# A change to a kernel

A Trainium2 kernel in raw Bass. Each change is traced through the code before it is run; then its result is given, and at the end why.

## The inputs

From the reference program:

~~~python
D_MODEL = 1024
BATCH = 1
SEQ = 1024
DEPTH = 2
BRANCH_WIDTH = 512
N_BRANCHES = 3
NORM_EPS = 1e-6
RWKV_HEADS = 8
RWKV_HEAD_DIM = 64
RWKV_WIDTH = RWKV_HEADS * RWKV_HEAD_DIM
RWKV_DECAY_LORA = 64
RWKV_AAA_LORA = 64
RWKV_VRES_LORA = 32
RWKV_GN_EPS = 64e-5
RWKV_SHIFT_SIZES = (RWKV_WIDTH, RWKV_WIDTH, RWKV_WIDTH, RWKV_DECAY_LORA, RWKV_AAA_LORA)
RWKV_SHIFT_COLS = 3 * RWKV_WIDTH + RWKV_DECAY_LORA + RWKV_AAA_LORA
GMLP_WIDTH = 512
GMLP_GROUPS = 8
GMLP_GROUP_DIM = GMLP_WIDTH // GMLP_GROUPS
GMLP_CHUNK = 128
GMLP_LN_EPS = 1e-5
MLA_HEADS = 8
MLA_Q_LORA = 384
MLA_KV_LORA = 256
MLA_NOPE = 64
MLA_ROPE = 32
MLA_V = 64
MLA_WIDTH = MLA_HEADS * MLA_V
ROPE_THETA = 10000.0
ATTN_BLOCK = 128
IN_SEG_SIZES = (RWKV_SHIFT_COLS, RWKV_WIDTH,
                GMLP_WIDTH, GMLP_WIDTH, GMLP_WIDTH,
                MLA_Q_LORA, MLA_KV_LORA, MLA_ROPE, MLA_WIDTH,
                N_BRANCHES * D_MODEL)
IN_COLS = sum(IN_SEG_SIZES)
~~~

The reference program's inputs, by name, type and shape:

~~~text
x: float32 [1, 1024, 1024]
positions: int32 [1, 1024]
w_in: float32 [2, 1024, 7968]
pre_norm: float32 [2, 1024]
post_norm: float32 [2, 1024]
rwkv_mu: float32 [2, 1664]
rwkv_w0: float32 [2, 512]
rwkv_w_up: float32 [2, 64, 512]
rwkv_a0: float32 [2, 512]
rwkv_a_up: float32 [2, 64, 512]
rwkv_k_k: float32 [2, 512]
rwkv_k_a: float32 [2, 512]
rwkv_r_k: float32 [2, 8, 64]
rwkv_ln_w: float32 [2, 512]
rwkv_ln_b: float32 [2, 512]
rwkv_v0: float32 [1, 512]
rwkv_v_down: float32 [1, 1024, 32]
rwkv_v_up: float32 [1, 32, 512]
gmlp_ln_w: float32 [2, 512]
gmlp_ln_b: float32 [2, 512]
gmlp_w_s: float32 [2, 8, 128, 128]
gmlp_b_s: float32 [2, 8, 128]
mla_q_norm: float32 [2, 384]
mla_w_uq: float32 [2, 384, 768]
mla_kv_norm: float32 [2, 256]
mla_w_ukv: float32 [2, 256, 1024]
w_branch: float32 [2, 3, 512, 1024]
w_out: float32 [2, 1024, 1024]
~~~

## The kernel

This version passes the check below. Parts that the changes do not touch are left out, as marked.

~~~python
import math
from contextlib import ExitStack
import numpy as np
import concourse.bass as bass
from concourse import mybir
F32 = mybir.dt.float32
F32R = mybir.dt.float32r
I32 = mybir.dt.int32
ACT = mybir.ActivationFunctionType
ALU = mybir.AluOpType
AX = mybir.AxisListType
P = 128
D = 1024
KD = D // P
T = 1024
HALF = 512
L = 2
BW = 512
NBR = 3
CH = 128
NC = T // CH
HD = 64
NH = 8
NP = NH // 2
# ... lines 25 to 28 left out
NORM_EPS, GN_EPS, LN_EPS = 1e-6, 64e-5, 1e-5
# ... lines 30 to 36 left out
N_RW = 14
T_GU = N_RW
# ... lines 39 to 43 left out
PAR = {}
_at = 0
for _name, _n in (("pre", 8), ("post", 8), ("mu", N_RW), ("w0", 4), ("a0", 4), ("k_k", 4), ("k_a", 4),
                  ("r_k", 4), ("ln_w", 4), ("ln_b", 4), ("v0", 4), ("q_norm", 3), ("kv_norm", 2), ("flag", 1)):
    PAR[_name] = _at
# ... lines 49 to 52 left out
for _name, _n in (("ident", P), ("blocks", P), ("amask", 4 * P), ("unit", P), ("level", 6 * HD),
# ... lines 54 to 56 left out
N_CON = _at
# ... lines 58 to 61 left out
def two(ps, b0, rows=slice(0, P)):
    return ps[rows, b0:b0 + 2, :].rearrange("p b n -> p (b n)")
def row(t, j):
    return t[:, bass.ds(j, 1), :].rearrange("p o t -> p (o t)")
class Stream:
    def __init__(self, nc, g, ctx, tag, source, first, n, view=None):
        self.nc, self.g, self.source, self.first, self.n = nc, g, source, first, n
        if view is None:
            self.raw = ctx.enter_context(nc.sbuf_tensor(f"{tag}_raw", [P, 2, KD, P], F32))
            self.parts = ctx.enter_context(nc.sbuf_tensor(f"{tag}_parts", [P, 2, 2, KD, P], F32R))
        else:
            self.raw, self.parts = view
        self.loaded, self.rounded, self.split_done, self.done = (
            [g.sem(f"{tag}_{name}{u}") for u in range(2)] for name in ("loaded", "rounded", "split", "done"))
    def load(self, sp, i, u):
        sp.dma_start(self.raw[:, u], self.source[bass.ds(self.first + 2 * i + u, 1)].rearrange("o p k m -> p (o k) m"))\
            .then_inc(self.loaded[u], 16)
    def loads(self, sp):
# ... lines 80 to 90 stand in the diff
    def rounds(self, act, empty):
        for u in range(2):
            self.round(act, 0, u)
        self.more_rounds(act, empty)
    def more_rounds(self, act, empty):
        with act.Fori(0, self.n // 2 - 1) as i:
            for u in range(2):
                act.wait_ge(self.done[u], i + 1)
                empty(i, u)
                self.round(act, i + 1, u)
        for u in range(2):
            act.wait_ge(self.done[u], self.n // 2)
            empty(self.n // 2 - 1, u)
    def split(self, pool, i, u):
        pool.wait_ge(self.rounded[u], i + 1)
        self.nc.gpsimd.tensor_tensor(self.parts[:, u, 1], self.raw[:, u], self.parts[:, u, 0].bitcast(F32), ALU.subtract)\
# ... lines 107 to 111 left out
    def more_splits(self, pool):
        with pool.Fori(1, self.n // 2) as i:
            for u in range(2):
                self.split(pool, i, u)
    def products(self, k, u, rhs, banks):
        return products_of_parts(self.nc, k, lambda b: self.g.ps[:, banks[u] + b, :], lambda part: self.parts[:, u, part, k, :], rhs)
    def project(self, pe, rhs, banks, free, first=0):
        with pe.Fori(first, self.n // 2) as i:
            for u in range(2):
# ... lines 121 to 124 left out
                mm.then_inc(self.done[u], 1)
def products_of_parts(nc, k, out, weights, rhs):
    for w, x in ((0, 0), (0, 1), (1, 0)):
        for b in range(2):
            mm = nc.tensor.matmul(out(b), weights(w), rhs[:, x, k, b * HALF:(b + 1) * HALF],
                                  start=k == 0 and (w, x) == (0, 0), stop=k == KD - 1 and w == 1)
    return mm
def rwkv_project_phase(nc, g, l, h, mix):
    with ExitStack() as ctx:
        raw = g.y[:, 8:10, :].rearrange("p u (k m) -> p u k m", k=KD)
        parts = ctx.enter_context(nc.sbuf_tensor("rp_parts", [P, 2, 2, KD, P], F32R))
        w = Stream(nc, g, ctx, "rp", g.d_wt, l * N_WT, N_RW, (raw, parts))
        shifted = g.y[:, 4:8, :].rearrange("p a t -> p (a t)")[:, 0:2 * (T + 1)].rearrange("p (u t) -> p u t", u=2)
        diff = g.y[:, 0:2, :]
        x, x_rstd = g.y, g.y[:, 11, :]
        free, mixed = ([g.loop_sems(f"rp_{name}{u}")[0] for u in range(2)] for name in ("free", "mixed"))
        diffed = [g.sem(f"rp_diff{u}") for u in range(2)]
        par_loaded, zeroed, scaled, rounded, even_split, odd_split, spilled = g.sems(
            "par_loaded rp_zeroed h_scaled h_rounded h_even_split h_odd_split h_spilled")
        g.start()
        block = ctx.enter_context(nc.Block())
        @block.sync
        def _(sp):
            sp.dma_start(g.par[:, :], g.d_par[bass.ds(l, 1)].rearrange("o p n -> p (o n)")).then_inc(par_loaded, 16)
            for u in range(2):
# ... lines 150 to 158 stand in the diff
                w.split(pool, 0, u)
            for k in range(1, KD, 2):
                pool.wait_ge(rounded, k + 1)
                nc.gpsimd.tensor_tensor(h[:, 1, k, :], mix[:, k, :], h[:, 0, k, :].bitcast(F32), ALU.subtract).then_inc(odd_split, 1)
            w.more_splits(pool)
        @block.tensor
        def _(pe):
            for u in range(2):
                pe.wait_ge(w.split_done[u], 1)
            for k in range(KD):
                pe.wait_ge(odd_split if k % 2 else even_split, k // 2 + 1)
                for u in range(2):
                    mm = w.products(k, u, h, (0, 2))
                    if k == KD - 1:
                        mm.then_inc(w.done[u], 1)
            w.project(pe, h, (0, 2), free, 1)
        @block.scalar
        def _(act):
            for u in range(2):
                w.round(act, 0, u)
            for k in range(KD):
                act.wait_ge(scaled, k + 1)
                nc.scalar.activation(h[:, 0, k, :], mix[:, k, :], ACT.Copy).then_inc(rounded, 1)
            def empty(i, u):
                act.wait_ge(mixed[u], i + 1)
                act.wait_ge(zeroed, 1)
                nc.scalar.activation(shifted[:, u, 1:T + 1], two(g.ps, 2 * u), ACT.Copy).then_inc(free[u], 1)
            w.more_rounds(act, empty)
        @block.vector
        def _(dve):
            dve.wait_ge(par_loaded, 16)
            for k in range(KD):
                nc.vector.scalar_tensor_tensor(mix[:, k, :], x[:, k, :], g.pcol("pre", k), x_rstd, ALU.mult, ALU.mult).then_inc(scaled, 1)
                if k % 2:
                    dve.wait_ge(rounded, k)
                    nc.vector.tensor_tensor(h[:, 1, k - 1, :], mix[:, k - 1, :], h[:, 0, k - 1, :].bitcast(F32), ALU.subtract)\
                        .then_inc(even_split, 1)
            dve.wait_ge(scaled, KD)
            nc.vector.memset(shifted[:, :, 0:1], 0.0).then_inc(zeroed, 1)
            dve.wait_ge(zeroed, 1)
            with dve.Fori(0, N_RW // 2) as i:
                for u in range(2):
                    dve.wait_ge(free[u], i + 2)
                    nc.vector.tensor_tensor(diff[:, u, :], shifted[:, u, 0:T], shifted[:, u, 1:T + 1], ALU.subtract).then_inc(diffed[u], 1)
                    dve.wait_ge(diffed[u], i + 1)
                    nc.vector.scalar_tensor_tensor(row(mix, i * 2 + u), diff[:, u, :], g.par[:, bass.ds(i * 2 + (u + PAR["mu"]), 1)],
                                                   shifted[:, u, 1:T + 1], ALU.mult, ALU.add).then_inc(mixed[u], 1)
def rwkv_prepare_phase(nc, g, l, mix, ar, decay, v):
    with ExitStack() as ctx:
        def sb(name, *shape):
            return ctx.enter_context(nc.sbuf_tensor(name, [P, *shape], F32))
        up = sb("up", 2, 3, P)
        sg, csum, em = (sb(n, 2, NC, CH + 1) for n in ("sg", "csum", "em"))
        cm, ep = sg, csum
        a, vg, fk, rk = (sb(n, 2, T) for n in ("a_gate", "v_gate", "fk", "rk"))
# ... lines 214 to 223 stand in the diff
        both = range(2)
        def chunks(ap):
            return ap.rearrange("p (c t) -> p c t", c=NC)
        def pcol(name, j):
# ... lines 228 to 277 stand in the diff
                    act.wait_ge(s["kk_max"], i * 2 + u + 1)
                    nc.scalar.activation(rn[:, u, :], fk[:, u, :], ACT.Ln, scale=float(2 ** KK_SHIFT)).then_inc(s["rn_ln"], 1)
                for u in both:
                    act.wait_ge(s["rn_ln"], i * 2 + u + 1)
                    nc.scalar.activation(rn[:, u, :], rn[:, u, :], ACT.Exp, scale=-0.5, bias=g.eps(0.5 * KK_SHIFT * math.log(2.0)))\
                        .then_inc(s["rn_done"], 1)
                for u in both:
                    act.wait_ge(s["cm_done"], i * 2 + u + 1)
                    nc.scalar.activation(ep[:, u], cm[:, u], ACT.Exp, scale=-DECAY)
                    nc.scalar.activation(em[:, u], cm[:, u], ACT.Exp, scale=DECAY).then_inc(s["e_done"], 1)
        @block.gpsimd
        def _(pool):
# ... lines 290 to 296 stand in the diff
                    pool.wait_ge(s["vg_done"], i * 2 + u + 1)
# ... lines 298 to 308 stand in the diff
                    nc.vector.tensor_scalar(fk[:, u, :], two(ps, 6), 1e-24, None, ALU.max).then_inc(s["kk_max"], 1)
                for u in both:
                    dve.wait_ge(s["sg_done"], i * 2 + u + 1)
                    nc.vector.tensor_tensor_scan(csum[:, u].rearrange("p c t -> p (c t)"), g.con("restart"),
                                                 sg[:, u].rearrange("p c t -> p (c t)"), 0.0, ALU.mult, ALU.add).then_inc(s["csum_done"], 1)
                for u in both:
                    dve.wait_ge(s["csum_done"], i * 2 + u + 1)
                    nc.vector.tensor_tensor(cm[:, u], csum[:, u], bc(csum[:, u, :, CH // 2:CH // 2 + 1], P, NC, CH + 1), ALU.subtract)\
                        .then_inc(s["cm_done"], 1)
                for u in both:
                    dve.wait_ge(s["a_done"], i * 2 + u + 1)
                    dve.wait_ge(s["rn_ln"], i * 2 + u + 1)
                    nc.vector.tensor_scalar(fk[:, u, :], a[:, u, :], 1.0, pcol("k_a", i * 2 + u), ALU.subtract, ALU.mult).then_inc(s["f_done"], 1)
                for u in both:
                    dve.wait_ge(s["f_done"], i * 2 + u + 1)
                    dve.wait_ge(s["kk_raw"], i * 2 + u + 1)
                    k = row(mix, i * 2 + (u + 4))
                    nc.vector.scalar_tensor_tensor(k, fk[:, u, :], 1.0, k, ALU.add, ALU.mult).then_inc(s["k_done"], 1)
                for u in both:
                    dve.wait_ge(s["vgated"], i * 2 + u + 1)
                    nc.vector.scalar_tensor_tensor(row(v, i * 2 + u), vg[:, u, :], g.pcol("flag", 0), row(mix, i * 2 + (u + 8)), ALU.mult, ALU.add)\
                        .then_inc(s["v_done"], 1)
                for u in both:
                    dve.wait_ge(s["k_done"], i * 2 + u + 1)
                    dve.wait_ge(s["v_done"], i * 2 + u + 1)
                    nc.vector.scalar_tensor_tensor(rk[:, u, :], row(mix, i * 2 + u), pcol("r_k", i * 2 + u), row(mix, i * 2 + (u + 4)),
                                                   ALU.mult, ALU.mult).then_inc(s["rk_done"], 1)
                for u in both:
# ... lines 337 to 346 stand in the diff
                for u in both:
                    dve.wait_ge(s["b_done"], i * 2 + u + 1)
                    dve.wait_ge(s["ar_done"], i * 2 + u + 1)
                    dve.wait_ge(s["rk_done"], i * 2 + u + 1)
                    nc.vector.tensor_tensor(chunks(row(mix, i * 2 + u)), em[:, u, :, 1:CH + 1], chunks(a[:, u, :]), ALU.mult)
                    k = row(mix, i * 2 + (u + 4))
# ... lines 353 to 359 stand in the diff
            return ctx.enter_context(nc.sbuf_tensor(name, [P, *shape], F32))
        bp, kp = sb("b_padded", NP, 2, CH), sb("k_padded", NP, 2, CH)
        a_in, v_in = sb("a_in", NP, CH), sb("v_in", NP, CH)
        am = g.y[:, 0:NP, :].rearrange("p j t -> p (j t)").rearrange("p (h x t) -> p h x t", h=NH, x=4)
        ab, xi = (mix[:, n, :].rearrange("p (h t) -> p h t", h=NH) for n in (12, 13))
        gi = sb("inverse", NH, CH)
        zm = sb("z_masked", NH, CH // 2)
        bkt, vt = sb("bk_tokens", 2, NP, 2, HD), sb("v_tokens", NH, HD)
        bt, kt = (bkt[:, n, :, :, :].rearrange("p j o i -> p (j o) i") for n in range(2))
        ws, us = sb("w_in_sbuf", NH, HD), sb("u_in_sbuf", NH, HD)
        st, st2, sbd = sb("state", NP, HD), sb("state_sum", NP, HD), sb("state_diag", NP, 2, HD)
        ps = g.ps
# ... lines 372 to 374 left out
        s = dict(zip(names, g.loop_sems(*["rc_" + n for n in names])))
        zeroed, padded, copied = g.sems("rc_zeroed rc_padded rc_v_copied")
        g.start()
        block = ctx.enter_context(nc.Block())
        bf, kf = mix[:, 0:NP, :], mix[:, NP:2 * NP, :]
        yf = bf
        def tokens(c):
            return bass.ds(c * CH, CH)
        def n_rows(lev):
            return CH if lev < 6 else HD
        def odd(ap, n):
            return ap.rearrange("p h (b two n) -> p h b two n", two=2, n=n)[:, :, :, 1, :]
        @block.sync
        def _(sp):
            sp.wait_ge(g.v_stored, l * 16 + 32)
            sp.sem_inc(copied, 1)
        @block.gpsimd
        def _(pool):
# ... lines 393 to 395 left out
            with pool.Fori(0, NC) as c:
                pool.wait_ge(s["a_staged"], c + 1)
                pool.wait_ge(s["a_made"], c * NH + 1)
                for half in range(2):
                    rows = slice(half * HD, half * HD + HD)
# ... lines 401 to 407 left out
                nc.gpsimd.tensor_copy(a_in[:, :, :], ar[:, :, bass.ds(c, 1), 0, :].rearrange("p j o t -> p j (o t)")).then_inc(s["a_staged"], 1)
        @block.tensor
        def _(pe):
            ident = g.con("ident")
            with pe.Fori(0, NC) as c:
# ... lines 413 to 418 left out
                for odd_head in range(2):
                    rows = slice(odd_head * HD, odd_head * HD + HD)
                    for n, src in enumerate((bp, kp)):
                        for j in range(NP):
                            cols = slice((n * NP + j) * HD, (n * NP + j + 1) * HD)
# ... lines 424 to 535 left out
        def _(dve):
            nc.vector.memset(st[:, :, :], 0.0).then_inc(zeroed, 1)
            nc.vector.memset(decay[:, :, NC - 1:NC], 0.0).then_inc(zeroed, 1)
            nc.vector.memset(sbd[:, :, :, :], 0.0).then_inc(zeroed, 1)
            dve.wait_ge(zeroed, 3)
            amask = g.con("amask")
            with dve.Fori(0, NC) as c:
                for q in range(2):
                    heads = slice(4 * q, 4 * q + 4)
# ... lines 545 to 551 left out
                    nc.vector.tensor_tensor(gi[:, heads, :], am[:, heads, 0, :], bc(g.con("unit").unsqueeze(1), P, 4, CH), ALU.mult)\
                        .then_inc(s["unit_done"], 1)
                    dve.wait_ge(s["unit_done"], c * 2 + q + 2)
                    nc.vector.tensor_tensor(gi[:, heads, :], gi[:, heads, :], bc(g.con("ident").unsqueeze(1), P, 4, CH), ALU.add)\
                        .then_inc(s["g_ready"], 1)
                def mask_z(lev, q):
                    mask = g.con("level")[:, (lev - 1) * HD:lev * HD]
                    dve.wait_ge(s["z_made"], c * 12 + 2 * (lev - 1) + q + 2)
                    nc.vector.tensor_tensor(zm[:, 4 * q:4 * q + 4, :], ps[:, q, 0:4 * HD].rearrange("p (h n) -> p h n", h=4),
                                            bc(mask.unsqueeze(1), P, 4, HD), ALU.mult).then_inc(s["z_masked"], 1)
                def add_dg(lev, q):
# ... lines 563 to 565 left out
                    nc.vector.tensor_tensor(to, ps[0:n_rows(lev), 2 + q, 0:4 * HD].rearrange("p (h b n) -> p h b n", h=4, n=n), to, ALU.add)\
# ... lines 567 to 570 left out
                        add_dg(lev - 1, 1)
                    add_dg(lev, 0)
                    mask_z(lev, 1)
                add_dg(6, 1)
                dve.wait_ge(s["s_made"], c + 2)
                dve.wait_ge(s["state_ready"], c + 1)
                nc.vector.tensor_tensor(st2[:, :, :], ps[:, 1, 0:NP * HD].rearrange("p (j i) -> p j i", j=NP), st[:, :, :], ALU.add)\
                    .then_inc(s["s_added"], 1)
                dve.wait_ge(s["s_added"], c + 2)
                nc.vector.tensor_tensor(st[:, :, :], st2[:, :, :], bc(decay[:, :, bass.ds(c, 1)], P, NP, HD), ALU.mult).then_inc(s["s_scaled"], 1)
                dve.wait_ge(s["s_scaled"], c + 2)
                nc.vector.tensor_copy(sbd[0:HD, :, 0, :], st[0:HD, :, :])
# ... lines 583 to 592 stand in the diff
        @block.sync
        def _(sp):
            sp.dma_start(h[:, :, :, :].bitcast(F32), g.d_h).then_inc(h_loaded, 16)
# ... lines 596 to 633 stand in the diff
            return ctx.enter_context(nc.sbuf_tensor(name, [P, *shape], F32))
        w = Stream(nc, g, ctx, "gu", g.d_wt, l * N_WT + T_GU, 4)
        wgv = sb("gv_raw", 2, BW)
        wgv_parts = ctx.enter_context(nc.sbuf_tensor("gv_parts", [P, 2, KD, BW], F32R))
        gv = g.y[:, 8:12, :].rearrange("p a t -> p (a t)").rearrange("p (c n) -> p c n", c=NC)
        ln, ws, bs = sb("gmlp_ln", 2, BW), sb("mixing", NH, CH), sb("mixing_bias", NP, CH)
        stats, mv, rstd, t = sb("stats", NC, 6), sb("mean_var", NC, 2), sb("gv_rstd", NC), sb("mixed_v", 2, NP * CH)
        ps = g.ps
        free = [g.loop_sems(f"gu_free{u}")[0] for u in range(2)]
        gv_loaded = [g.sem(f"gv_loaded{u}") for u in range(2)]
        (gv_rounded, gv_split, ln_loaded, ws_loaded, bs_loaded, ws_masked, gv_made, gelued, stat, aggregated, logged, rooted, normed, scaled,
         shifted, mixed, biased, gated) = g.sems("gv_rounded gv_split ln_loaded ws_loaded bs_loaded ws_masked gv_made gelued stat aggregated "
                                                 "logged rooted normed scaled shifted mixed biased gated")
# ... lines 647 to 649 left out
        def _(sp):
            for k in range(KD):
                if k >= 2:
                    sp.wait_ge(gv_split, k - 1)
                sp.dma_start(wgv[:, k % 2, :], g.d_wgv[bass.ds(l, 1), :, k, :].rearrange("o p m -> p (o m)")).then_inc(gv_loaded[k % 2], 16)
            sp.dma_start(ln[:, :, :], g.d_gln[bass.ds(l, 1)].rearrange("o p a n -> p (o a) n")).then_inc(ln_loaded, 16)
            sp.dma_start(ws[:, :, :], g.d_ws[bass.ds(l, 1)].rearrange("o p h t -> p (o h) t")).then_inc(ws_loaded, 16)
            sp.dma_start(bs[:, :, :], g.d_bs[bass.ds(l, 1)].rearrange("o p j t -> p (o j) t")).then_inc(bs_loaded, 16)
            w.loads(sp)
# ... lines 659 to 688 left out
        def _(act):
# ... lines 690 to 697 left out
            def empty(i, u):
                nc.scalar.activation(row(g.y, i * 2 + (u + 4)), two(ps, 2 * u), ACT.Gelu).then_inc(free[u], 1)
            act.wait_ge(aggregated, NC)
            nc.scalar.activation(rstd[:, :], mv[:, :, 1], ACT.Ln, bias=g.eps(LN_EPS)).then_inc(logged, 1)
            act.wait_ge(logged, 1)
            nc.scalar.activation(rstd[:, :], rstd[:, :], ACT.Exp, scale=-0.5).then_inc(rooted, 1)
# ... lines 704 to 711 left out
        def _(dve):
# ... lines 713 to 721 left out
            dve.wait_ge(rooted, 1)
            for c in range(NC):
                nc.vector.tensor_scalar(gv[:, c, :], gv[:, c, :], mv[:, c, 0:1], rstd[:, c:c + 1], ALU.subtract, ALU.mult).then_inc(normed, 1)
            dve.wait_ge(ln_loaded, 16)
            for c in range(NC):
                dve.wait_ge(normed, c + 1)
                nc.vector.tensor_tensor(gv[:, c, :], gv[:, c, :], ln[:, 0, :], ALU.mult).then_inc(scaled, 1)
            for c in range(NC):
                dve.wait_ge(scaled, c + 1)
                nc.vector.tensor_tensor(gv[:, c, :], gv[:, c, :], ln[:, 1, :], ALU.add).then_inc(shifted, 1)
# ... lines 732 to 734 left out
            for c in range(NC):
# ... lines 736 to 738 left out
                nc.vector.tensor_tensor(t[:, c % 2, :], ps[:, 4 + c % 2, :], bs[:, :, :].rearrange("p j t -> p (j t)"), ALU.add).then_inc(biased, 1)
# ... lines 740 to 742 left out
def latent_phase(nc, g, l, h, lat, kr):
    with ExitStack() as ctx:
        def sb(name, *shape):
            return ctx.enter_context(nc.sbuf_tensor(name, [P, *shape], F32))
        w = Stream(nc, g, ctx, "la", g.d_wt, l * N_WT + T_LAT, N_LAT)
        sq, rstd, turned = sb("lat_sq", 2, T), sb("lat_rstd", 2, T), sb("turned", T)
        acc = g.y[:, 8:10, :]
        ps = g.ps
        free = [g.loop_sems(f"la_free{u}")[0] for u in range(2)]
        squared, used = ([g.loop_sems(f"la_{n}{u}")[0] for u in range(2)] for n in ("squared", "used"))
        summed, logged, rooted, rot = g.sems("la_summed la_logged la_rooted la_rot")
# ... lines 754 to 771 left out
        def _(act):
# ... lines 773 to 777 left out
            for n, width in ((0, Q_LORA), (1, KV_LORA)):
                act.wait_ge(summed, n + 1)
                nc.scalar.activation(rstd[:, n, :], ps[:, 4 + 2 * n:6 + 2 * n, :].rearrange("p b n -> p (b n)"), ACT.Ln,
                                     scale=1.0 / width, bias=g.eps(NORM_EPS)).then_inc(logged, 1)
# ... lines 782 to 805 left out
def attention_phase(nc, g, l, lat, kr):
    with ExitStack() as ctx:
        def sb(name, *shape):
            return ctx.enter_context(nc.sbuf_tensor(name, [P, *shape], F32))
# ... lines 810 to 815 left out
        ps = g.ps
# ... lines 817 to 918 left out
        def two(b0, rows):
            return ps[rows, b0:b0 + 2, :].rearrange("p b n -> p (b n)")
# ... lines 921 to 944 left out
        def _(dve):
            with dve.Fori(0, NP) as j:
# ... lines 947 to 953 left out
                def rowmax(m):
                    u, c = divmod(m, NC)
                    both = ps[:, 4 + 2 * (m % 2):6 + 2 * (m % 2), :].rearrange("p b n -> p (b n)")
# ... lines 957 to 987 left out
def gate_phase(nc, g, l, h):
    with ExitStack() as ctx:
# ... lines 990 to 1006 left out
        def _(act):
            def empty(i, u):
                act.wait_ge(free[u], i + 1)
                nc.scalar.activation(sig[:, u, :], two(g.ps, 2 * u), ACT.Sigmoid).then_inc(sig_ready[u], 1)
            w.rounds(act, empty)
        @block.vector
        def _(dve):
            with dve.Fori(0, N_GATE // 2) as i:
                for u in range(2):
                    y = row(g.y, i * 2 + u)
                    dve.wait_ge(sig_ready[u], i + 2)
                    nc.vector.tensor_tensor(t[:, u, :], two(g.ps, 2 * u), sig[:, u, :], ALU.mult).then_inc(free[u], 1)
                    dve.wait_ge(free[u], i + 2)
                    nc.vector.tensor_tensor(y, y, t[:, u, :], ALU.mult).then_inc(gated[u], 1)
def merge_phase(nc, g, l, h, mixed):
    with ExitStack() as ctx:
        raw = ctx.enter_context(nc.sbuf_tensor("merge_raw", [P, 2, KD, P], F32))
        parts = ctx.enter_context(nc.sbuf_tensor("merge_parts", [P, 2, 2, KD, P], F32R))
# ... lines 1025 to 1029 left out
        s = dict(zip(names, g.loop_sems(*["me_" + n for n in names])))
# ... lines 1031 to 1051 left out
        def _(pe):
            with pe.Fori(0, KD // 2) as i:
                for m in range(UN):
                    b0 = 4 * (m % 2)
# ... lines 1056 to 1061 left out
                    for k in range(4):
                        for b in range(2):
                            mm = nc.tensor.matmul(g.ps[:, b0 + 2 + b, :], branch[:, m % 2, k, :],
                                                  g.y[:, 4 * (m % NBR) + k, b * HALF:(b + 1) * HALF], start=k == 0, stop=k == 3)
                    mm.then_inc(s["made"], 1)
        @block.scalar
        def _(act):
            with act.Fori(0, KD // 2) as i:
                for m in range(UN):
                    act.wait_ge(loaded[m % 2], i * 48 + 16 * (m // 2) + 16)
                    act.wait_ge(s["gate_made"], i * UN + max(m, 1))
                    nc.scalar.activation(parts[:, m % 2, 0], raw[:, m % 2], ACT.Copy).then_inc(s["rounded"], 1)
# ... lines 1074 to 1077 left out
                    nc.scalar.activation(sig[:, (m - 1) % 2, :], two(g.ps, 4 * ((m - 1) % 2)), ACT.Sigmoid).then_inc(s["sig"], 1)
                act.wait_ge(s["gate_made"], i * UN + UN + 1)
                act.wait_ge(s["term"], i * UN + UN - 1)
                nc.scalar.activation(sig[:, 1, :], two(g.ps, 4), ACT.Sigmoid).then_inc(s["sig"], 1)
        @block.vector
        def _(dve):
            with dve.Fori(0, KD // 2) as i:
                for m in range(UN):
                    d, n = divmod(m, NBR)
                    out = row(mixed, i * 2 + d)
                    dve.wait_ge(s["sig"], i * UN + m + 2)
                    dve.wait_ge(s["made"], i * UN + m + 2)
                    if n == 0:
                        nc.vector.tensor_tensor(out, two(g.ps, 4 * (m % 2) + 2), sig[:, m % 2, :], ALU.mult).then_inc(s["term"], 1)
                    else:
                        nc.vector.tensor_tensor(t[:, n - 1, :], two(g.ps, 4 * (m % 2) + 2), sig[:, m % 2, :], ALU.mult).then_inc(s["term"], 1)
# ... lines 1094 to 1096 left out
                        nc.vector.tensor_tensor(out, out, t[:, n - 1, :], ALU.add).then_inc(s["added"], 1)
def out_phase(nc, g, l, h, mixed):
    with ExitStack() as ctx:
        w = Stream(nc, g, ctx, "ou", g.d_wo, l * KD, KD)
        acc, rstd = (ctx.enter_context(nc.sbuf_tensor(n, [P, T], F32)) for n in ("o_acc", "o_rstd"))
        sq = ctx.enter_context(nc.sbuf_tensor("o_sq", [P, 2, T], F32))
        x, o = g.y, mixed
        free = [g.loop_sems(f"ou_free{u}")[0] for u in range(2)]
        x_loaded, summed, logged, rooted, scaled, updated, stored, m_rounded, m_split, x_squared, x_summed = g.sems(
            "ou_x_loaded ou_summed ou_logged ou_rooted ou_scaled ou_updated ou_stored ou_m_rounded ou_m_split x_squared x_summed")
        squared, added = g.loop_sems("ou_squared", "ou_added")
        late_updated = g.sem("ou_late_updated")
        g.start()
        block = ctx.enter_context(nc.Block())
        on_pool = (1, 4, 6)
        update = {}
        for k in range(KD):
            sem = late_updated if k in on_pool else updated
# ... lines 1115 to 1122 stand in the diff
                sp.dma_start(g.d_out[:, k, :], x[:, k, :]).then_inc(stored, 16)
            sp.wait_ge(stored, 16 * KD)
        @block.gpsimd
        def _(pool):
            w.splits(pool)
            pool.wait_ge(x_loaded, 16)
            for k in on_pool:
                pool.wait_ge(scaled, k + 2)
                nc.gpsimd.tensor_tensor(x[:, k, :], x[:, k, :], o[:, k, :], ALU.add).then_inc(late_updated, 1)
        @block.tensor
        def _(pe):
            for u in range(2):
                pe.wait_ge(w.split_done[u], 1)
            for k in range(KD):
                pe.wait_ge(m_split, k + 1)
                for u in range(2):
                    mm = w.products(k, u, h, (0, 2))
                    if k == KD - 1:
                        mm.then_inc(w.done[u], 1)
            w.project(pe, h, (0, 2), free, 1)
            pe.wait_ge(added, KD + 1)
            for b in range(2):
                mm = nc.tensor.matmul(g.ps[:, 4 + b, :], g.ones[:, :], acc[:, b * HALF:(b + 1) * HALF], start=True, stop=True)
            mm.then_inc(summed, 1)
            sum_of_squares(nc, g, pe, sq, x_squared, x_summed)
        @block.scalar
        def _(act):
# ... lines 1150 to 1154 left out
            def empty(i, u):
                act.wait_ge(added, i * 2 + (u + 1))
                nc.scalar.activation(sq[:, 0, :], two(g.ps, 2 * u), ACT.Square).then_inc(squared, 1)
                nc.scalar.activation(row(o, i * 2 + u), two(g.ps, 2 * u), ACT.Copy).then_inc(free[u], 1)
            w.more_rounds(act, empty)
            act.wait_ge(summed, 1)
            nc.scalar.activation(rstd[:, :], two(g.ps, 4), ACT.Ln, scale=1.0 / D, bias=g.eps(NORM_EPS)).then_inc(logged, 1)
            act.wait_ge(logged, 1)
            nc.scalar.activation(rstd[:, :], rstd[:, :], ACT.Exp, scale=-0.5).then_inc(rooted, 1)
            for k in range(KD):
                act.wait_ge(*update[k])
                square(nc, g, act, sq, x, k, x_squared, x_summed)
            inverse_rms(nc, g, act, logged, 1, x_summed)
        @block.vector
        def _(dve):
            nc.vector.memset(acc[:, :], 0.0).then_inc(scaled, 1)
# ... lines 1171 to 1173 left out
            dve.wait_ge(scaled, 1)
            with dve.Fori(0, KD) as i:
                dve.wait_ge(squared, i + 2)
                dve.wait_ge(added, i + 1)
                nc.vector.tensor_tensor(acc[:, :], acc[:, :], sq[:, 0, :], ALU.add).then_inc(added, 1)
            dve.wait_ge(rooted, 1)
            dve.wait_ge(x_loaded, 16)
            for k in range(KD):
                nc.vector.scalar_tensor_tensor(o[:, k, :], o[:, k, :], g.pcol("post", k), rstd[:, :], ALU.mult, ALU.mult).then_inc(scaled, 1)
                if k not in on_pool:
                    dve.wait_ge(scaled, k + 2)
                    nc.vector.tensor_tensor(x[:, k, :], x[:, k, :], o[:, k, :], ALU.add).then_inc(updated, 1)
def square(nc, g, act, sq, x, k, squared, summed):
    if k >= 2:
        act.wait_ge(summed, k - 1)
    nc.scalar.activation(sq[:, k % 2, :], x[:, k, :], ACT.Square).then_inc(squared, 1)
def sum_of_squares(nc, g, pe, sq, squared, summed):
    for k in range(KD):
        pe.wait_ge(squared, k + 1)
# ... lines 1193 to 1195 left out
def inverse_rms(nc, g, act, logged, done, summed):
    act.wait_ge(summed, KD)
    nc.scalar.activation(g.y[:, 11, :], two(g.ps, 6), ACT.Ln, scale=1.0 / D, bias=g.eps(NORM_EPS)).then_inc(logged, 1)
    act.wait_ge(logged, done + 1)
    nc.scalar.activation(g.y[:, 11, :], g.y[:, 11, :], ACT.Exp, scale=-0.5)
def setup_phase(nc, g):
# ... lines 1202 to 1205 left out
    with ExitStack() as ctx:
        pos = ctx.enter_context(nc.sbuf_tensor("pos", [P, T], I32))
        ang, turns, rest = (ctx.enter_context(nc.sbuf_tensor(n, [P, T], F32)) for n in ("ang", "turns", "rest"))
        sq = ctx.enter_context(nc.sbuf_tensor("x_sq", [P, 2, T], F32))
        con_loaded, pos_loaded, x_copied, filled, step, zeroed, folded, roped, squared, summed, logged = g.sems(
            "con pos x_copied filled step zeroed folded roped squared summed logged")
        x_loaded = [g.sem(f"x_loaded{q}") for q in range(4)]
        zeros = ctx.enter_context(nc.sbuf_tensor("zeros", [P, NP, T], F32))
# ... lines 1214 to 1217 left out
        def _(sp):
# ... lines 1219 to 1222 left out
            sp.wait_ge(zeroed, 1)
            sp.dma_start(g.d_v, zeros[:, :, :]).then_inc(g.v_stored, 16)
# ... lines 1225 to 1235 left out
        def _(dve):
            nc.vector.memset(g.ones[:, :], 1.0).then_inc(filled, 1)
            nc.vector.memset(zeros[:, :, :], 0.0).then_inc(zeroed, 1)
# ... lines 1239 to 1265 left out
def build(nc, d_x, d_pos, d_con, d_par, d_wt, d_up, d_wgv, d_gln, d_ws, d_bs, d_whead, d_wv, d_wg, d_wb, d_wo, d_out):
# ... lines 1267 to 1269 left out
    g.d_h = nc.dram_tensor("h_parts", (P, 2, KD, T), F32).ap()
    g.d_v = nc.dram_tensor("v_first", (P, NP, T), F32).ap()
    g.small_values = [NORM_EPS, GN_EPS, LN_EPS, 0.5 * KK_SHIFT * math.log(2.0)]
    with ExitStack() as ctx:
        def sb(name, *shape):
            return ctx.enter_context(nc.sbuf_tensor(name, [P, *shape], F32))
        g.y = sb("y", NBR * NP, T)
        g.consts, g.ones, g.rope, g.par = sb("consts", N_CON), sb("ones", P), sb("rope", T), sb("par", N_PAR)
        g.small = sb("small", len(g.small_values))
        g.ps = ctx.enter_context(nc.psum_tensor("ps", [P, 8, HALF], F32))
        g.con = lambda name: g.consts[:, CON[name][0]:CON[name][0] + CON[name][1]]
        g.pcol = lambda name, k: g.par[:, PAR[name] + k:PAR[name] + k + 1]
        g.eps = lambda value: g.small[:, g.small_values.index(value):g.small_values.index(value) + 1]
# ... lines 1283 to 1289 left out
        g.sems = lambda names: [sem(n) for n in names.split()]
        def loop_sems(*names):
            got = [sem(n) for n in names]
            started.extend(got)
            return got
# ... lines 1295 to 1302 left out
        g.loop_sems, g.start = loop_sems, start
        setup_phase(nc, g)
        with nc.Fori(0, L) as l:
            with ExitStack() as rw:
                mix = rw.enter_context(nc.sbuf_tensor("mix", [P, N_RW, T], F32))
                ar = g.y[:, NP:NBR * NP, :].rearrange("p j t -> p (j t)").rearrange("p (j c x t) -> p j c x t", j=NP, c=NC, x=2)
                with nc.sbuf_tensor("h_first", [P, 2, KD, T], F32R, side="right") as h:
# ... lines 1310 to 1329 left out
def constants():
    con = np.zeros((P, N_CON), np.float32)
# ... lines 1332 to 1339 left out
    for lev in range(1, 7):
        n = 1 << lev
        cols = np.arange(P).reshape(-1, 2, n)[:, 1, :].reshape(1, -1)
# ... lines 1343 to 1357 left out
def lay_out(x, positions, w_in, pre_norm, post_norm, rwkv_mu, rwkv_w0, rwkv_w_up, rwkv_a0, rwkv_a_up, rwkv_k_k, rwkv_k_a, rwkv_r_k,
# ... lines 1359 to 1361 left out
    par, wt, up, wgv, gln, ws, bs, whead, wv, wg, wb, wo = ([] for _ in range(12))
    for l in range(L):
# ... lines 1364 to 1366 left out
        par.append(np.concatenate([columns(a) for a in (
            pre_norm[l], post_norm[l], np.concatenate([rwkv_mu[l], z(P)]), rwkv_w0[l], rwkv_a0[l], rwkv_k_k[l], rwkv_k_a[l],
            rwkv_r_k[l].reshape(-1), rwkv_ln_w[l], rwkv_ln_b[l], v0, mla_q_norm[l], mla_kv_norm[l],
            np.full(P, 1.0 if l else 0.0, np.float32))], 1))
# ... lines 1371 to 1378 left out
        for j in range(NP):
            cols = slice(j * P, (j + 1) * P)
# ... lines 1381 to 1416 left out
~~~

## The check

Each version is built for the chip and then run in the instruction-level simulator with its race detector on. The run must end, and the outputs must be finite and agree with the reference within bounds. A version can fail by a data race, a semaphore race, a deadlock, NaN or inf, wrong values, a read of memory that it has not written, or a refusal by the build. The simulator fills memory that was never written with NaN and refuses most reads of bytes that still belong to an earlier tile.

## Change 1, to the kernel above

~~~diff
--- before.py
+++ after.py
@@ -80,11 +80,13 @@
         for u in range(2):
             self.load(sp, 0, u)
         self.more_loads(sp)
-    def more_loads(self, sp):
+    def more_loads(self, sp, between=None):
         with sp.Fori(1, self.n // 2) as i:
             for u in range(2):
                 sp.wait_ge(self.split_done[u], i)
                 self.load(sp, i, u)
+            if between:
+                between(i)
     def round(self, act, i, u):
         act.wait_ge(self.loaded[u], i * 16 + 16)
         self.nc.scalar.activation(self.parts[:, u, 0], self.raw[:, u], ACT.Copy).then_inc(self.rounded[u], 1)
@@ -150,9 +152,12 @@
                 w.load(sp, 0, u)
             sp.wait_ge(even_split, KD // 2)
             sp.wait_ge(odd_split, KD // 2)
-            sp.dma_start(g.d_h, h[:, :, :, :].bitcast(F32)).then_inc(spilled, 16)
-            w.more_loads(sp)
-            sp.wait_ge(spilled, 16)
+            def spill(k):
+                sp.dma_start(g.d_h[:, :, bass.ds(k, 1), :], h[:, :, bass.ds(k, 1), :].bitcast(F32)).then_inc(spilled, 16)
+            w.more_loads(sp, lambda i: spill(i - 1))
+            for k in range(N_RW // 2 - 1, KD):
+                spill(k)
+            sp.wait_ge(spilled, 16 * KD)
         @block.gpsimd
         def _(pool):
             for u in range(2):
@@ -214,10 +219,12 @@
         kk, sq = g.y[:, 0:2, :], g.y[:, 2:4, :]
         rn = sq
         ps = g.ps
-        names = ("up_loaded", "tanhed", "z_ready", "sg_done", "csum_done", "cm_done", "e_done", "a_done", "vg_done", "vdiff",
-                 "vgated", "v_done", "kk_raw", "sq_done", "kk_sum", "kk_max", "rn_ln", "rn_done", "kk_done", "f_done",
-                 "k_done", "rk_done", "rk_sum", "step_done", "zeroed", "b_done", "ar_done", "v_loaded")
+        names = ("tanhed", "zw_ready", "zv_ready", "sg_done", "csum_done", "cm_done", "e_done", "a_done", "vg_done", "vdiff",
+                 "vgated", "v_done", "kk_raw", "sq_done", "kk_sum", "kk_max", "rn_ln", "rn_done", "f_done",
+                 "k_done", "rk_done", "rk_sum", "zeroed", "b_done", "ar_done", "v_loaded")
         s = dict(zip(names, g.sems(" ".join("pp_" + n for n in names))))
+        s["step_done"], s["kk_done"] = g.loop_sems("pp_step_done", "pp_kk_done")
+        s["first_done"], = g.loop_sems("pp_first_done")
         up_loaded = [g.sem(f"pp_up{u}") for u in range(2)]
         g.start()
         block = ctx.enter_context(nc.Block())
@@ -228,50 +235,62 @@
             return g.par[:, bass.ds(j + PAR[name], 1)]
         @block.sync
         def _(sp):
-            sp.dma_start(v[:, :, :], g.d_v).then_inc(s["v_loaded"], 16)
-            with sp.Fori(0, NP // 2) as i:
-                for u in both:
-                    sp.wait_ge(s["step_done"], i * 2 + 1)
+            for i in range(NP // 2):
+                for u in both:
+                    if i:
+                        sp.wait_ge(s["zv_ready"], i * 2 + u - 1)
                     sp.dma_start(up[:, u], g.d_up[bass.ds(l * NP + 2 * i + u, 1)].rearrange("o p a m -> p (o a) m")).then_inc(up_loaded[u], 16)
-            sp.wait_ge(s["step_done"], NP + 1)
+                if i == 0:
+                    sp.dma_start(v[:, :, :], g.d_v).then_inc(s["v_loaded"], 16)
+            sp.wait_ge(s["step_done"], NP // 2 + 1)
             sp.dma_start(g.d_v, v[:, :, :]).then_inc(g.v_stored, 16)
         @block.tensor
         def _(pe):
             pe.wait_ge(s["tanhed"], 1)
             with pe.Fori(0, NP // 2) as i:
-                for u in both:
-                    if u:
-                        pe.wait_ge(s["sg_done"], i * 2 + 1)
-                        pe.wait_ge(s["vg_done"], i * 2 + 1)
-                    pe.wait_ge(up_loaded[u], i * 16 + 16)
+                def project_up(u, parts):
+                    for n in parts:
+                        for b in range(2):
+                            mm = nc.tensor.matmul(ps[:, 2 * n + b, :], up[:, u, n, :], mix[:, 13 if n == 2 else 12, b * HALF:(b + 1) * HALF],
+                                                  start=True, stop=True)
+                    return mm
+                def head_sums(b0, src):
                     for b in range(2):
-                        cols = slice(b * HALF, (b + 1) * HALF)
-                        for n in range(3):
-                            mm = nc.tensor.matmul(ps[:, 2 * n + b, :], up[:, u, n, :], mix[:, 13 if n == 2 else 12, cols], start=True, stop=True)
-                    mm.then_inc(s["z_ready"], 1)
+                        mm = nc.tensor.matmul(ps[:, b0 + b, :], g.con("blocks"), src[:, b * HALF:(b + 1) * HALF], start=True, stop=True)
+                    return mm
                 for u in both:
                     pe.wait_ge(s["sq_done"], i * 2 + u + 1)
                     if u:
                         pe.wait_ge(s["kk_max"], i * 2 + 1)
-                    for b in range(2):
-                        mm = nc.tensor.matmul(ps[:, 6 + b, :], g.con("blocks"), sq[:, u, b * HALF:(b + 1) * HALF], start=True, stop=True)
-                    mm.then_inc(s["kk_sum"], 1)
+                    else:
+                        pe.wait_ge(s["first_done"], i + 1)
+                    head_sums(6, sq[:, u, :]).then_inc(s["kk_sum"], 1)
+                    pe.wait_ge(up_loaded[u], i * 16 + 16)
+                    if u:
+                        pe.wait_ge(s["sg_done"], i * 2 + 1)
+                    project_up(u, (0,)).then_inc(s["zw_ready"], 1)
+                    if u:
+                        pe.wait_ge(s["vg_done"], i * 2 + 1)
+                    else:
+                        pe.wait_ge(s["step_done"], i + 1)
+                    project_up(u, (1, 2)).then_inc(s["zv_ready"], 1)
                 for u in both:
                     pe.wait_ge(s["rk_done"], i * 2 + u + 1)
-                    for b in range(2):
-                        mm = nc.tensor.matmul(ps[:, 2 * u + b, :], g.con("blocks"), rk[:, u, b * HALF:(b + 1) * HALF], start=True, stop=True)
-                    mm.then_inc(s["rk_sum"], 1)
+                    pe.wait_ge(s["vg_done" if u else "kk_max"], i * 2 + 2)
+                    head_sums(4 if u else 6, rk[:, u, :]).then_inc(s["rk_sum"], 1)
         @block.scalar
         def _(act):
             nc.scalar.activation(mix[0:W_LORA, 12, :], mix[0:W_LORA, 12, :], ACT.Tanh).then_inc(s["tanhed"], 1)
             with act.Fori(0, NP // 2) as i:
                 for u in both:
-                    act.wait_ge(s["step_done"], i * 2 + 1)
+                    act.wait_ge(s["kk_done"], i * 2 + u + 1)
                     nc.scalar.activation(sq[:, u, :], row(mix, i * 2 + (u + 4)), ACT.Square, scale=pcol("k_k", i * 2 + u)).then_inc(s["sq_done"], 1)
                 for u in both:
-                    act.wait_ge(s["z_ready"], i * 2 + u + 1)
+                    act.wait_ge(s["zw_ready"], i * 2 + u + 1)
                     act.wait_ge(s["zeroed"], i * 2 + u + 1)
                     nc.scalar.activation(sg[:, u, :, 1:CH + 1], chunks(two(ps, 0)), ACT.Sigmoid, bias=pcol("w0", i * 2 + u)).then_inc(s["sg_done"], 1)
+                    act.wait_ge(s["zv_ready"], i * 2 + u + 1)
+                    act.wait_ge(s["step_done"], i + 1)
                     nc.scalar.activation(a[:, u, :], two(ps, 2), ACT.Sigmoid, bias=pcol("a0", i * 2 + u)).then_inc(s["a_done"], 1)
                     nc.scalar.activation(vg[:, u, :], two(ps, 4), ACT.Sigmoid, bias=pcol("v0", i * 2 + u)).then_inc(s["vg_done"], 1)
                 for u in both:
@@ -290,7 +309,7 @@
             pool.wait_ge(s["v_loaded"], 16)
             with pool.Fori(0, NP // 2) as i:
                 for u in both:
-                    pool.wait_ge(s["step_done"], i * 2 + 1)
+                    pool.wait_ge(s["step_done"], i + 1)
                     nc.gpsimd.tensor_tensor(rk[:, u, :], row(v, i * 2 + u), row(mix, i * 2 + (u + 8)), ALU.subtract).then_inc(s["vdiff"], 1)
                 for u in both:
                     pool.wait_ge(s["vdiff"], i * 2 + u + 1)
@@ -298,11 +317,11 @@
                     nc.gpsimd.tensor_tensor(vg[:, u, :], rk[:, u, :], vg[:, u, :], ALU.mult).then_inc(s["vgated"], 1)
         @block.vector
         def _(dve):
-            dve.sem_inc(s["step_done"], 1)
+            for u in both:
+                nc.vector.memset(sg[:, u, :, 0:1], 0.0).then_inc(s["zeroed"], 1)
             with dve.Fori(0, NP // 2) as i:
                 for u in both:
-                    dve.wait_ge(s["step_done"], i * 2 + 1)
-                    nc.vector.memset(sg[:, u, :, 0:1], 0.0).then_inc(s["zeroed"], 1)
+                    dve.wait_ge(s["step_done"], i + 1)
                     nc.vector.tensor_scalar(kk[:, u, :], row(mix, i * 2 + (u + 4)), pcol("k_k", i * 2 + u), None, ALU.mult).then_inc(s["kk_raw"], 1)
                 for u in both:
                     dve.wait_ge(s["kk_sum"], i * 2 + u + 1)
@@ -337,10 +356,11 @@
                     dve.wait_ge(s["rn_done"], i * 2 + u + 1)
                     nc.vector.tensor_tensor(kk[:, u, :], kk[:, u, :], rn[:, u, :], ALU.mult).then_inc(s["kk_done"], 1)
                 for u in both:
-                    dve.wait_ge(s["kk_done"], i * 2 + u + 1)
+                    dve.wait_ge(s["kk_done"], i * 2 + u + 2)
                     nc.vector.tensor_tensor(a[:, u, :], a[:, u, :], kk[:, u, :], ALU.mult).then_inc(s["b_done"], 1)
                 for u in both:
                     dve.wait_ge(s["e_done"], i * 2 + u + 1)
+                    nc.vector.memset(sg[:, u, :, 0:1], 0.0).then_inc(s["zeroed"], 1)
                     arj = ar[:, bass.ds(i * 2 + u, 1)].rearrange("p o c x t -> p (o c) x t")
                     nc.vector.scalar_tensor_tensor(arj[:, :, 0, :], ep[:, u, :, 0:CH], -1.0, chunks(kk[:, u, :]), ALU.mult, ALU.mult)
                     nc.vector.tensor_tensor(arj[:, :, 1, :], ep[:, u, :, 1:CH + 1], chunks(row(mix, i * 2 + u)), ALU.mult).then_inc(s["ar_done"], 1)
@@ -353,7 +373,8 @@
                     nc.vector.tensor_tensor(chunks(k), em[:, u, :, 1:CH + 1], chunks(k), ALU.mult)
                     nc.vector.tensor_tensor(row(decay, i * 2 + u)[:, 0:NC - 1], ep[:, u, 0:NC - 1, CH], em[:, u, 1:NC, 0], ALU.mult)
                     dve.wait_ge(s["rk_sum"], i * 2 + u + 1)
-                    nc.vector.tensor_tensor(row(mix, i * 2 + (u + 8)), two(ps, 2 * u), row(v, i * 2 + u), ALU.mult).then_inc(s["step_done"], 1)
+                    nc.vector.tensor_tensor(row(mix, i * 2 + (u + 8)), two(ps, 4 if u else 6), row(v, i * 2 + u), ALU.mult)\
+                        .then_inc(s["step_done" if u else "first_done"], 1)
 def rwkv_chunk_phase(nc, g, l, mix, ar, decay, v):
     with ExitStack() as ctx:
         def sb(name, *shape):
@@ -583,10 +604,10 @@
                 nc.vector.tensor_copy(sbd[HD:P, :, 1, :], st[HD:P, :, :]).then_inc(s["state_ready"], 1)
 def rwkv_finish_phase(nc, g, l, mix, h):
     with ExitStack() as ctx:
-        yc, sq, lg = (ctx.enter_context(nc.sbuf_tensor(n, [P, T], F32)) for n in ("gn_centred", "gn_sq", "gn_lg"))
+        yc, sq, lg = (ctx.enter_context(nc.sbuf_tensor(n, [P, 2, T], F32)) for n in ("gn_centred", "gn_sq", "gn_lg"))
         ps = g.ps
         names = ("mean", "centred", "squared", "var", "ln", "rstd", "scaled", "done")
-        s = dict(zip(names, g.loop_sems(*["gn_" + n for n in names])))
+        mean, centred, squared, var, logged, rooted, scaled, done = g.sems(" ".join("gn_" + n for n in names))
         h_loaded = g.sem("h_loaded")
         g.start()
         block = ctx.enter_context(nc.Block())
@@ -596,38 +617,55 @@
             sp.wait_ge(h_loaded, 16)
         @block.tensor
         def _(pe):
-            with pe.Fori(0, NP) as j:
-                pe.wait_ge(s["centred"], j + 1)
+            def head_sums(b0, src):
                 for b in range(2):
-                    mm = nc.tensor.matmul(ps[:, b, :], g.con("blocks"), mix[:, bass.ds(j, 1), b * HALF:(b + 1) * HALF].rearrange("p o t -> p (o t)"),
-                                          start=True, stop=True)
-                mm.then_inc(s["mean"], 1)
-                pe.wait_ge(s["squared"], j + 2)
-                for b in range(2):
-                    mm = nc.tensor.matmul(ps[:, 2 + b, :], g.con("blocks"), sq[:, b * HALF:(b + 1) * HALF], start=True, stop=True)
-                mm.then_inc(s["var"], 1)
+                    mm = nc.tensor.matmul(ps[:, b0 + b, :], g.con("blocks"), src[:, b * HALF:(b + 1) * HALF], start=True, stop=True)
+                return mm
+            for j in range(NP + 1):
+                if j < NP:
+                    if j >= 2:
+                        pe.wait_ge(centred, j - 1)
+                    head_sums(2 * (j % 2), mix[:, j, :]).then_inc(mean, 1)
+                if j:
+                    pe.wait_ge(squared, j)
+                    if j >= 3:
+                        pe.wait_ge(logged, j - 2)
+                    head_sums(4 + 2 * ((j - 1) % 2), sq[:, (j - 1) % 2, :]).then_inc(var, 1)
         @block.scalar
         def _(act):
-            with act.Fori(0, NP) as j:
-                act.wait_ge(s["centred"], j + 2)
-                nc.scalar.activation(sq[:, :], yc[:, :], ACT.Square).then_inc(s["squared"], 1)
-                act.wait_ge(s["var"], j + 2)
-                act.wait_ge(s["scaled"], j + 1)
-                nc.scalar.activation(lg[:, :], two(ps, 2), ACT.Ln, scale=1.0 / HD, bias=g.eps(GN_EPS)).then_inc(s["ln"], 1)
-                act.wait_ge(s["ln"], j + 2)
-                nc.scalar.activation(lg[:, :], lg[:, :], ACT.Exp, scale=-0.5).then_inc(s["rstd"], 1)
+            def square(j):
+                act.wait_ge(centred, j + 1)
+                if j >= 2:
+                    act.wait_ge(var, j - 1)
+                nc.scalar.activation(sq[:, j % 2, :], yc[:, j % 2, :], ACT.Square).then_inc(squared, 1)
+            square(0)
+            for j in range(NP):
+                if j + 1 < NP:
+                    square(j + 1)
+                act.wait_ge(var, j + 1)
+                if j >= 2:
+                    act.wait_ge(scaled, j - 1)
+                nc.scalar.activation(lg[:, j % 2, :], two(ps, 4 + 2 * (j % 2)), ACT.Ln, scale=1.0 / HD, bias=g.eps(GN_EPS)).then_inc(logged, 1)
+                act.wait_ge(logged, j + 1)
+                nc.scalar.activation(lg[:, j % 2, :], lg[:, j % 2, :], ACT.Exp, scale=-0.5).then_inc(rooted, 1)
         @block.vector
         def _(dve):
-            with dve.Fori(0, NP) as j:
-                dve.wait_ge(s["mean"], j + 2)
-                dve.wait_ge(s["done"], j + 1)
-                nc.vector.scalar_tensor_tensor(yc[:, :], two(ps, 0), -1.0 / HD, row(mix, j), ALU.mult, ALU.add).then_inc(s["centred"], 1)
-                dve.wait_ge(s["rstd"], j + 2)
-                nc.vector.scalar_tensor_tensor(yc[:, :], yc[:, :], g.par[:, bass.ds(j + PAR["ln_w"], 1)], lg[:, :], ALU.mult, ALU.mult)\
-                    .then_inc(s["scaled"], 1)
-                dve.wait_ge(s["scaled"], j + 2)
-                nc.vector.scalar_tensor_tensor(row(g.y, j), yc[:, :], g.par[:, bass.ds(j + PAR["ln_b"], 1)], row(mix, j + 8), ALU.add, ALU.add)\
-                    .then_inc(s["done"], 1)
+            def centre(j):
+                dve.wait_ge(mean, j + 1)
+                if j >= 2:
+                    dve.wait_ge(done, j - 1)
+                nc.vector.scalar_tensor_tensor(yc[:, j % 2, :], two(ps, 2 * (j % 2)), -1.0 / HD, mix[:, j, :], ALU.mult, ALU.add).then_inc(centred, 1)
+            centre(0)
+            centre(1)
+            for j in range(NP):
+                dve.wait_ge(rooted, j + 1)
+                nc.vector.scalar_tensor_tensor(yc[:, j % 2, :], yc[:, j % 2, :], g.pcol("ln_w", j), lg[:, j % 2, :], ALU.mult, ALU.mult)\
+                    .then_inc(scaled, 1)
+                dve.wait_ge(scaled, j + 1)
+                nc.vector.scalar_tensor_tensor(g.y[:, j, :], yc[:, j % 2, :], g.pcol("ln_b", j), mix[:, 8 + j, :], ALU.add, ALU.add)\
+                    .then_inc(done, 1)
+                if j + 2 < NP:
+                    centre(j + 2)
 def gmlp_phase(nc, g, l, h):
     with ExitStack() as ctx:
         def sb(name, *shape):
@@ -1115,8 +1153,10 @@
             update[k] = (sem, sum(1 for n in range(k + 1) if (n in on_pool) == (k in on_pool)))
         @block.sync
         def _(sp):
+            for u in range(2):
+                w.load(sp, 0, u)
             sp.dma_start(x[:, 0:KD, :], g.d_out).then_inc(x_loaded, 16)
-            w.loads(sp)
+            w.more_loads(sp)
             sp.wait_ge(x_loaded, 16)
             for k in range(KD):
                 sp.wait_ge(*update[k])
~~~

### Trace

1. Hunks in order.
 - `more_loads` gains `between`, called once per trip of `Fori(1, self.n // 2)`.
 - Project phase: one spill DMA of `h` becomes eight slices to `g.d_h`; `spilled` is waited at `16 * KD`.
 - Prepare names: `z_ready` splits into `zw_ready` and `zv_ready`; `step_done`, `kk_done` and `first_done` become loop semaphores.
 - Prepare sync: static loop, `up` reloads gated by `zv_ready`, the load of `v` placed after the first two.
 - Prepare tensor: kk sums (banks 6-7) move ahead of the up-projections (banks 0-5); rk sums use banks 6-7 and 4-5.
 - Prepare scalar: the Square waits on `kk_done`; the `a` activation waits on `zv_ready` and `step_done`.
 - Pool: `step_done` threshold becomes `i + 1`.
 - Vector: the `sg` memset moves, `kk_done` threshold becomes `+ 2`, and `first_done`/`step_done` are incremented at the end.
 - Finish phase: `yc`, `sq`, `lg` doubled, loops unrolled, mean in banks 0-3, var in banks 4-7.
 - Out phase: weight loads for trip 0 go before the load of `x`.

2. Spill. N_RW = 14, so the Fori runs i = 1..6 and calls `spill(0)` to `spill(5)`; then `range(6, 8)` adds 6 and 7. That is eight DMAs of 16, total 128 = `16 * KD`. Is every slice final? `sp.wait_ge(even_split, KD // 2)` and the odd one stand before any spill, and each split follows its `rounded`. Only the full total is waited, so partial counts mislead nobody. Source and destination are both [P, 2, 1, T]. Closed.

3. Initial value of a loop semaphore. `start` is in unseen lines, but the printed waits fix it. In the out phase `dve.wait_ge(added, i + 1)` at i = 0 precedes the first increment of `added` on that same queue, so the start is at least 1. After KD increments `pe.wait_ge(added, KD + 1)` must be met, and `wait_ge(squared, i + 2)` after one increment is meant to wait for it. So the start is 1. In the changed code `wait_ge(s["step_done"], NP // 2 + 1)` is 3 after two increments, which fits. The same holds for `kk_done`: `dve.wait_ge(s["kk_done"], i * 2 + u + 2)` wants 2 after the first increment.

4. Prepare sync. i = 0: `up[:, 0]` and `up[:, 1]` load without a wait, then `v`. i = 1: waits `zv_ready` at 1 and 2. `zv_ready` comes on the last matmul of part (1, 2), after part 0 of the same `u`; matmuls complete in program order, so the overwritten `up` slot has been read. `up_loaded[u]` is waited at 16 and then 32. Closed.

5. PE banks. For u = 0, `first_done` at i + 1 covers the previous trip's vector read of banks 6-7. For u = 1, `kk_max` at 2i + 1 covers the read of the first sum. Part 0 at u = 1 waits `sg_done`; at u = 0 the earlier reader of banks 0-1 precedes `first_done`, because the vector scan waits `sg_done`. Parts 1 and 2 are covered by `step_done` or `vg_done`. The rk sum at banks 6-7 waits `kk_max` at 2i + 2; the one at banks 4-5 waits `vg_done` at 2i + 2. The bank hand-overs hold.

6. Scalar Square, traced with numbers. The line is `act.wait_ge(s["kk_done"], i * 2 + u + 1)` inside `for u in both`.
 - i = 0, u = 0: needs 1, has 1, passes; `sq_done` becomes 1.
 - i = 0, u = 1: needs 2. Who raises `kk_done` to 2?
 The only increment in the phase is the vector line `nc.vector.tensor_tensor(kk[:, u, :], kk[:, u, :], rn[:, u, :], ALU.mult).then_inc(s["kk_done"], 1)`, so the first such multiply of trip 0 must run first.

7. What that multiply needs. It stands behind `dve.wait_ge(s["rn_done"], i * 2 + u + 1)`, that is 1. `rn_done` is incremented by the scalar Exp, which follows the Square loop on the scalar queue. The scalar queue stands at the u = 1 wait, so that Exp is never reached.
 Could the vector queue get there by another route? It also stops earlier: its loop waits `kk_sum` at 2 before the second `kk_max`. `kk_sum` 2 comes from the PE at u = 1, after `pe.wait_ge(s["sq_done"], 2)`, and `sq_done` 2 is the very Square being held. So two cycles exist: scalar waits vector, vector waits PE or scalar, PE waits scalar.

8. Could another count rescue it? For the reuse of `sq` slot u by trip i, the previous multiply of that slot leaves `kk_done` at 1 + 2(i - 1) + u + 1 = 2i + u. The wait asks one more than this. At i = 1, u = 0 it would ask 3, which is the end-of-trip value, and at u = 1 it would ask 4, again produced only in the same trip. The removed line `act.wait_ge(s["step_done"], i * 2 + 1)` had no `u` in it; the new one does. A start of 2 would pass the first trip, but step 3 fixes it at 1. The vector line with `+ 2` would moreover be met early with a start of 2. The hang is certain in layer 0, independent of schedule.

9. Other prepare edits. `zeroed` is 2 after the two memsets ahead of the loop and rises by 2 per trip; scalar asks 2i + u + 1. The in-loop memset of `sg` column 0 follows `e_done`, after the scalar reads of `cm`, the same buffer. Later reads use `em` and `ep`, not `sg`. Pool's `rk` rewrite waits for `step_done` at i + 1, past the earlier rk sums. Sound.

10. Finish phase. PE order is mean0, mean1, var0, mean2 (after `centred` 1), var1, mean3, var2 (after `logged` 1), var3. Scalar does square 0, square 1, ln 0, exp 0, then square 2, which needs `centred` 3; the vector engine supplies that after `done` 1, which needs only `rooted` 1. No cycle. `yc` slot reuse waits `done`, `sq` reuse waits `var`, and `lg` reuse waits `scaled`. `head_sums(4 + 2 * ((j - 1) % 2), ...)` stays within banks 4-7. The three buffers grow by 12 KiB per partition together; the total cannot be formed from the printed lines.

11. Out phase. `w.load(sp, 0, u)` twice then `w.more_loads(sp)` equals `w.loads`, with `x` between. `x_loaded` is still waited at 16. Closed.

12. Weighing. One fault was found: at trip 0, u = 1, the scalar queue waits for `kk_done` 2, which can only come from work behind that same wait. It is met in the first layer's prepare phase, on every schedule, ahead of the finish and out phases. No value, bank or memory fault precedes it in the printed lines. The forecast is a deadlock.

Verdict before the run: it deadlocks (chance of passing: 3 in 100).

### Result

The version deadlocked.

~~~text
DeadlockException: Deadlock detected!
simulate(): machine quiescent with 11 timeline(s) still parked — deadlock:
  The program has branches, so an instruction said to be still to come may never run.
  Core 0: PE is stuck at I-808 (EventSemaphore, just before kernel.py:259): s13 (Sem113) is 1 and must be >= 2. SP I-1271 (EventSemaphore) would add 1, but comes 46 instructions after I-6004, where SP is stuck; 46 more instructions would add to it.
  Core 0: ACT is stuck at I-6009 (FusedRegOps, just before kernel.py:287): s27 (Sem127) is 1 and must be >= 2. SP I-725 (EventSemaphore, just after kernel.py:1337) adds 1 on each pass of its loop, and SP is stuck in that loop at I-6004; 11 more instructions would add to it.
  Core 0: SP is stuck at I-6004 (FusedRegOps, just before kernel.py:242): s2 (Sem102) is 1 and must be >= 2. ACT I-557 (Activation, kernel.py:92) adds 1 on each pass of its loop, and ACT is stuck in that loop at I-6009; 23 more instructions would add to it.
  Core 0: DVE is stuck at I-1052 (TensorScalarPt
~~~

## Trying a fix

Step 6 found this fault: ACT's s27, at 1 and needing 2, is `kk_done`; PE's s13, also 1 against 2, fits `sq_done`. The message is cut at DVE. A repair must ask only for the previous trip's multiplies, 2i + 1 counting the start, for both `u`.

~~~diff
--- before.py
+++ after.py
@@ -284,5 +284,5 @@
             with act.Fori(0, NP // 2) as i:
                 for u in both:
-                    act.wait_ge(s["kk_done"], i * 2 + u + 1)
+                    act.wait_ge(s["kk_done"], i * 2 + 1)
                     nc.scalar.activation(sq[:, u, :], row(mix, i * 2 + (u + 4)), ACT.Square, scale=pcol("k_k", i * 2 + u)).then_inc(s["sq_done"], 1)
                 for u in both:
~~~

Trip 0 asks for 1, which the start supplies; trip 1 asks for 3, reached once both multiplies of trip 0 have read `rn`. The next increment depends on the new Square, so it cannot overtake the wait. The Square still need not wait for `step_done`. No buffer or semaphore is added. The remaining risk is a fault in the rest of prepare, the finish phase or the out phase, which the hang kept from running; the recounted waits there hold. Chance of passing: 89 in 100.

The patched version passed the check.

The run confirms that the one changed wait ends the hang and that no fault hidden behind it fails the check; the patched version was not run on a chip. The patch cures the fault. "must ask" for "2i + 1" at "both `u`" is too strong: slot 0 in trip 1 needs only 2, by step 8's 2i + u, so the patch orders more there than the slot needs. No other printed wait needs mending.

## Why change 1 failed

The rule comes from the code: a queue must not wait for a count that only work behind that wait can bring about. Before the change the same place waited for `step_done` at `i * 2 + 1`, with no `u` in it, a count that the vector queue raised once ahead of its loop and after that only at the end of a trip, behind its multiplies. The Trainium skill's account of hangs names unsatisfiable waits as a cause, so a chip would hang too (not run).

The trace in hindsight. Steps 6 and 7 decided the case and hold. Step 3 inferred the start value of 1 from printed waits because the body of `start` is left out; the message bears it out. Step 8's counts hold as well, and its 2i + u is the least that the slot needs. The closures of steps 5, 10 and 11 lie after or beside the hang; the patched version, which differs only in this wait, agrees with them in the simulator, though no run tested those hunks alone.

To carry over. When a wait is moved to another semaphore or its threshold is changed, run the threshold for every slot of the first trips, and check that the increment it asks for does not depend, directly or through other queues, on work behind that wait.
